# A change to a kernel

A Trainium2 kernel in raw Bass. Each change is traced through the code before it is run; then its result is given, and at the end why.

## The inputs

From the reference program:

~~~python
D_MODEL = 1024
BATCH = 1
SEQ = 1024
DEPTH = 1
DEC_BATCH = 8
DEC_SEQ = 4
PAST_LEN = 512
PAGE_SIZE = 128
N_META = 16
MIX_WIDTH = D_MODEL
POOL_WIDTH = MIX_WIDTH // 2
POOL_WINDOWS = (2, 4, 8, 16)
POOL_GROUP = POOL_WIDTH // len(POOL_WINDOWS)
POOL_HIST = max(POOL_WINDOWS) - 1
ATTN_WIDTH = MIX_WIDTH - POOL_WIDTH
HEAD_DIM = 64
N_HEADS = ATTN_WIDTH // HEAD_DIM
SB_BLOCK = 128
SB_BIAS_HI = -2.0
SB_BIAS_LO = -9.0
N_GROUPS = 4
EXPERTS_PER_GROUP = 8
N_EXPERTS = N_GROUPS * EXPERTS_PER_GROUP
TOP_K = 2
D_EXPERT = D_MODEL // 2
MOE_BLOCK = 64
EPS = 1e-6
kernel_name = 'hymba_pool_stickbreak_hmoe_step'
_drawn_inputs = setup_inputs
def setup_inputs(seed: int = 0) -> dict:
    key = jax.random.key(seed)
    ks = jax.random.split(key, 24)
    f32 = jnp.float32
    n_pages = PAST_LEN // PAGE_SIZE
    n_used = DEC_BATCH * n_pages
    n_phys = n_used + n_used // 4
    nrm = lambda k, shape, s: jax.random.normal(k, shape, f32) * s
    page_table = jax.random.permutation(ks[5], n_phys)[:n_used].reshape(DEC_BATCH, n_pages).astype(jnp.int32)
    sb_bias = jnp.broadcast_to(jnp.linspace(SB_BIAS_HI, SB_BIAS_LO, N_HEADS, dtype=f32), (DEPTH, N_HEADS)) + nrm(ks[20], (DEPTH, N_HEADS), 0.05)
    return {
        'x_prompt': nrm(ks[0], (BATCH, SEQ, D_MODEL), 1.0),
        'x_sample': nrm(ks[1], (DEC_BATCH, DEC_SEQ, D_MODEL), 1.0),
        'cache_k': nrm(ks[2], (DEPTH, n_phys, PAGE_SIZE, N_HEADS, HEAD_DIM), 1.0),
        'cache_v': nrm(ks[3], (DEPTH, n_phys, PAGE_SIZE, N_HEADS, HEAD_DIM), 1.0),
        'state_pool': nrm(ks[4], (DEPTH, DEC_BATCH, POOL_HIST, POOL_WIDTH), 1.0),
        'page_table': page_table,
        'meta_tokens': nrm(ks[6], (N_META, D_MODEL), 1.0),
        'norm_mix': 1.0 + nrm(ks[7], (DEPTH, D_MODEL), 0.02),
        'w_in': nrm(ks[8], (DEPTH, D_MODEL, POOL_WIDTH + 3 * ATTN_WIDTH), D_MODEL ** -0.5),
        'g_q': 1.0 + nrm(ks[9], (DEPTH, HEAD_DIM), 0.02),
        'g_k': 1.0 + nrm(ks[10], (DEPTH, HEAD_DIM), 0.02),
        'sb_bias': sb_bias,
        'w_pool': nrm(ks[11], (DEPTH, len(POOL_WINDOWS), POOL_GROUP, POOL_GROUP), POOL_GROUP ** -0.5),
        'pool_scale': 1.0 + nrm(ks[12], (DEPTH, POOL_WIDTH), 0.02),
        'w_out': nrm(ks[13], (DEPTH, MIX_WIDTH, D_MODEL), MIX_WIDTH ** -0.5),
        'norm_ffn': 1.0 + nrm(ks[14], (DEPTH, D_MODEL), 0.02),
        'w_group': nrm(ks[15], (DEPTH, D_MODEL, N_GROUPS), D_MODEL ** -0.5),
        'w_expert': nrm(ks[16], (DEPTH, D_MODEL, N_EXPERTS), D_MODEL ** -0.5),
        'w_gate': nrm(ks[17], (DEPTH, N_EXPERTS, D_MODEL, D_EXPERT), D_MODEL ** -0.5),
        'w_up': nrm(ks[18], (DEPTH, N_EXPERTS, D_MODEL, D_EXPERT), D_MODEL ** -0.5),
        'w_down': nrm(ks[19], (DEPTH, N_EXPERTS, D_EXPERT, D_MODEL), D_EXPERT ** -0.5),
    }
def setup_inputs(seed=0):
    import zlib
    import numpy as np
    out = dict(_drawn_inputs(seed))
    spreads = {}
    factors = {'g_q': 23.775, 'pool_scale': 2.938, 'norm_ffn': 3.341}
    for name, (base, spread) in spreads.items():
        noise = np.random.default_rng([zlib.crc32(name.encode()), seed]).standard_normal(out[name].shape)
        drawn = base * np.exp(spread * noise) if base else spread * noise
        out[name] = __import__('jax').numpy.asarray(drawn.astype(out[name].dtype))
    for name, factor in factors.items():
        out[name] = (out[name] * factor).astype(out[name].dtype)
    return out
~~~

## The kernel

This version passes the check below. Parts that the changes do not touch are left out, as marked.

~~~python
import math
import concourse.bass as bass
from concourse import mybir
F32 = mybir.dt.float32
F32R = mybir.dt.float32r
I32 = mybir.dt.int32
U32 = mybir.dt.uint32
ACT = mybir.ActivationFunctionType
ALU = mybir.AluOpType
AXX = mybir.AxisListType.X
P = 128
D = 1024
# ... lines 13 to 15 left out
DB, DS = 8, 4
TS = DB * DS
T = TP + TS
NT = -(-T // P)
ROWS = [min(P, T - P * t) for t in range(NT)]
LAST = NT - 1
TAILP = TP - P * LAST
H, HD = 8, 64
# ... lines 24 to 30 left out
NPG = PAST // PAGE
EPS = 1e-6
CG = 256
# ... lines 34 to 37 left out
PIECES = [(0, 512), (512, 512), (1024, T - 1024)]
UCOLS = -(-T // 3)
UPIECES = [(UCOLS * i, min(UCOLS, T - UCOLS * i)) for i in range(3)]
NE, NGRP, EPG = 32, 4, 8
F = D // 2
FT = F // P
CAP = 96
OVB = 2 * T // CAP
NBLK = NE + OVB
NOVC = OVB + 3
NCOL = NE + NOVC
OVMAX = -(-T // CAP) - 1
# ... lines 50 to 56 stand in the diff
class Chain:
    def __init__(self, eng, sem):
        self.eng, self.sem, self.n = eng, sem, 0
    def done(self, ins):
        self.n += 1
        ins.then_inc(self.sem, 1)
        return self.n
    def settle(self):
        self.eng.wait_ge(self.sem, self.n)
    def link(self, ins):
        self.done(ins)
        self.settle()
def hybrid_step(nc, x_prompt, x_sample, cache_k, cache_v, state_pool, page_table, meta_tokens,
# ... lines 70 to 84 left out
    PAIR = 64
    PAIRED = PAIR + ROWS[-1]
    HI_COLS, GAP, LO_COLS = slice(0, ROWS[-1]), slice(ROWS[-1], PAIR), slice(PAIR, PAIRED)
# ... lines 88 to 121 left out
    rs, at = place("rs", [P, 2], F32, at)
# ... lines 123 to 125 left out
    lo_sum, _ = place("lo_sum", [ROWS[-1], 2 * CG], F32, at_c)
# ... lines 127 to 160 left out
    NVS = 2
# ... lines 162 to 193 left out
    xmid, at_e = place("xmid", [P, NT, D], F32, at_q)
    w_part = 4 * KT * CG
    OCOLS = [(0, CG), (CG, 2 * CG), (3 * CG, CG)]
    NO = len(OCOLS)
    at_o = [at_m + 512, at_e, at_m + 512 + w_part]
    wo_raw = [place(f"wo_raw{n}", [P, KT, OCOLS[n][1]], F32, at_o[n])[0] for n in range(NO)]
# ... lines 200 to 202 left out
    for n in range(1, NO):
        for lst, nm in ((wo_hi, "wo_hi"), (wo_lo, "wo_lo")):
            tns, at = place(f"{nm}{n}", [P, KT, OCOLS[n][1]], F32R, at)
# ... lines 206 to 216 left out
    xg, xeT, yo = [], [], []
    at = at_e + size
    for i in range(2):
        tns, at = place(f"xg{i}", [P, D], F32, at)
        xg.append(tns)
# ... lines 222 to 242 left out
    gffn, at = place("gffn", [P, D], F32, at_u)
    nT = [place(f"nT{i}", [P, KT, P], F32, at_e + 4 * D * i)[0] for i in range(2)]
# ... lines 245 to 258 left out
    def slot_tables(q):
        lo, n = BATCHES[q][0], BATCHES[q][1] - BATCHES[q][0]
        if q < 2:
            return row_oh[:, :, 0:n, :], rhs[:, :, 0:n, :]
        at = lo - BATCHES[2][0]
        return late_oh[:, :, at:at + n, :], late_rhs[:, :, at:at + n, :]
    (before, ones, io_row, io4, io8, jt, tok, io_slot, gmx, goh, gex, gw, oh, mx, gt, rk, rsum, eb, bsum) = table(at_a, at_ss, (
        ("before", [P, P], F32), ("ones", [P, P], F32), ("io_row", [P, P], F32), ("io4", [P, NGRP], F32),
        ("io8", [P, EPG], F32), ("jt", [P, OVMAX], F32), ("tok", [P, NT], F32), ("io_slot", [P, CAP], F32), ("gmx", [P, NT], F32),
        ("goh", [P, NT, NGRP], F32), ("gex", [P, NT, NGRP], F32), ("gw", [P, NT], F32), ("oh", [P, 2, NT, EPG], F32),
        ("mx", [P, 2, NT], F32), ("gt", [P, 2, NT], F32), ("rk", [P, 2, NT], F32),
        ("rsum", [P, NT], F32), ("eb", [P, NT, NE], F32), ("bsum", [P, NT, NE], F32)))
# ... lines 271 to 304 left out
    TAIL = units.index((LAST, 0))
    def o_ps(t):
        return bank[:, 6 + tiles.index(t) % 2, :].rearrange("p (c n) -> p c n", n=P)
# ... lines 308 to 367 left out
    def smp_out(part, g, rows):
        lo = PAIR * part + TAILP + SQ * DS * g
# ... lines 370 to 375 left out
    def sem(name):
        return nc.alloc_semaphore(name)
# ... lines 378 to 386 left out
    s_xs = sem("x_normed")
# ... lines 388 to 391 left out
    s_lt = sem("last_tile_low_products_copied")
# ... lines 393 to 442 left out
    s_qz = sem("q_spread")
    s_wold = [sem(f"w_out_loaded{n}") for n in range(NO)]
    s_woh = sem("w_out_hi_ready")
    s_wol = sem("w_out_lo_ready")
    s_xr = [sem(f"residual_loaded{t}") for t in range(NT)]
    s_wo = sem("w_out_product")
    s_xm = sem("residual_added")
    s_wr = sem("router_weights_loaded")
    s_wg = sem("router_gain_applied")
    s_tbl = sem("router_tables_ready")
# ... lines 453 to 458 stand in the diff
    s_lgp = sem("logits_product")
    s_lg = sem("logits_ready")
    s_nst = [sem(f"rows_stored{i}") for i in range(2)]
    s_yst = sem("residual_stored")
    s_gx = sem("group_shifted")
    s_ge = sem("group_exp")
    s_eb = sem("experts_marked")
    s_rkp = sem("ranks_product")
    s_ohr = sem("slot_one_hots")
    s_tbp = sem("tables_product")
# ... lines 469 to 504 left out
    def v_steps(t):
        return [steps.index(("v", half, t)) for half in range(2)]
# ... lines 507 to 509 left out
    ends = [steps.index(("v", 0, LAST)) + 1] + [NT * n for n in range(2, 7)] + [NS + NUS // 2, NS + NUS]
    wsteps = [(0, t) for t in tiles] + [(n, t) for t in range(NT) for n in (1, 2)]
    obank = [0, 1, 2, 3, 4, 5, 0, 1, 2, 3] + [s % 3 for s in range(9, len(wsteps) - 1)]
# ... lines 513 to 516 left out
    def tile_done(t):
        return wsteps.index((NO - 1, t)) + 1
    def out_ps(s):
        return bank[:, obank[s], 0:OCOLS[wsteps[s][0]][1]]
# ... lines 521 to 524 left out
    def norm_ps(t):
        return bank[:, 4:6, :].rearrange("p b (c n) -> p (b c) n", n=P)
    def wide_ps(s):
        return bank[:, (4, 5, 2, 3)[s - NS] if s < NS + 4 else 4 + (s - NS) % 2, :]
    def pool_ps(g, piece):
        n = [n for n, pieces in enumerate(pool_slots) if (g, piece) in pieces][0]
        at = ROWS[-1] * pool_slots[n].index((g, piece))
        turn = tiles.index(units[pool_from + n - 2][0])
# ... lines 533 to 535 left out
    k_scr = nc.dram_tensor("k_scr", [DB, NPG, PAGE, AW], F32).ap()
    v_scr = nc.dram_tensor("v_scr", [DB, NPG, PAGE, AW], F32).ap()
# ... lines 538 to 574 left out
    assert not {parts.index((NE - 1, j)) % NWS for j in range(3)} & set(OVER[0])
    def slot_of(b, i, j):
        return parts.index((b, j)) % NWS if type(b) is int else OVER[i][j]
# ... lines 578 to 587 left out
    def loaded(b, i, j):
        turns = {len([c for c in range(3 * NE) if c % NWS == n]) for n in OVER[i]}
        assert type(b) is int or len(turns) == 1
        return 16 * (parts.index((b, j)) // NWS + 1) if type(b) is int else 8 * (b - i) + 16 * (max(turns) + 1 - NE // 2)
# ... lines 592 to 613 left out
    with nc.allow_non_contiguous_dma(reason="small vectors and broadcasts"), blk as block:
        @block.sync
        def _(sp):
# ... lines 617 to 637 left out
            def copy_page(n):
                src, dst = ((cache_k, k_scr), (cache_v, v_scr))[n // (DB * NPG)]
                b, j = n // NPG % DB, n % NPG
                page = sp.value_load(pt_sb[0:1, b * NPG + j:b * NPG + j + 1], min_val=0, max_val=cache_k.shape[0] - 1)
                sp.dma_start(dst[b, j].rearrange("(a p) d -> a p d", a=1),
                             src[bass.ds(page, 1), :, :, :].rearrange("a p h d -> a p (h d)")).then_inc(s_cp, 16)
            def load_v_up(t):
                if t >= NVS:
                    sp.wait_ge(s_dv, t - NVS + 1)
                dst, loaded = v_up[t % NVS], s_vup[t % NVS]
                if t == 0:
                    sp.dma_start(dst[1:16, :], v_all[0:15, :]).then_inc(loaded, 16)
                    sp.dma_start(dst[16:P, :], v_all[15:P - 1, :]).then_inc(loaded, 16)
                elif t < LAST:
                    sp.dma_start(dst[:, :], v_all[P * t - 1:P * t + P - 1, :]).then_inc(loaded, 16)
                else:
                    sp.dma_start(dst[0:TAILP, :], v_all[P * t - 1:TP - 1, :]).then_inc(loaded, 16)
# ... lines 655 to 743 left out
            def load_w_out(n):
                lo, cols = OCOLS[n]
                sp.dma_start(wo_raw[n][:, :, :], w_out_v[:, :, lo:lo + cols]).then_inc(s_wold[n], 16)
# ... lines 747 to 756 left out
            for t in tiles:
                lo = P * t - META
                if t == 0:
                    sp.dma_start(xmid[0:META, 0, :], meta_tokens).then_inc(s_xr[t], 16)
                    sp.dma_start(xmid[META:P, 0, :], x_prompt[0, 0:P - META, :]).then_inc(s_xr[t], 16)
                elif t < LAST:
                    sp.dma_start(xmid[:, t, :], x_prompt[0, lo:lo + P, :]).then_inc(s_xr[t], 32)
                else:
                    sp.dma_start(xmid[0:TAILP, t, :], x_prompt[0, lo:SEQ, :]).then_inc(s_xr[t], 16)
                    sp.dma_start(xmid[TAILP:TAILP + TS, t, :],
# ... lines 767 to 770 left out
            sp.wait_ge(s_wo, NT)
            sp.dma_start(gffn[:, :], norm_ffn.to_broadcast([P, D])).then_inc(s_wr, 16)
# ... lines 773 to 775 left out
            def load_half(j, e, b, i, half):
                part = (gate_v, up_v, down_v)[j][slice(e, e + 1) if type(e) is int else bass.ds(e, 1)].rearrange("a p k f -> (a p) k f")
                dst = weights_of(b, i, j)
                h = dst.shape[1] // 2
                k = slice(h * half, h * half + h)
                sp.dma_start(dst[:, k, :], part[:, k, :]).then_inc(s_wl[slot_of(b, i, j)][half], 16)
# ... lines 782 to 804 left out
            for t in range(NT):
                r = ROWS[t]
                if t == LAST:
                    sp.wait_ge(s_wo, len(wsteps))
                    load_part(6)
                if t == 7:
                    sp.wait_ge(s_wo, tile_done(t))
                    load_part(4)
                sp.wait_ge(s_n2, t + 1)
                sp.dma_start(n_scr[row0(t):row0(t) + r, :], xg[t % 2][0:r, :]).then_inc(s_nst[t % 2], 16)
                sp.dma_start(y_all[row0(t):row0(t) + r, :], xmid[0:r, t, :]).then_inc(s_yst, 16)
                if t == LAST:
                    load_part(7)
                if t in (1, 3, 5):
                    sp.wait_ge(s_wo, tile_done(t))
                    load_part({1: 0, 3: 1, 5: 3}[t])
                if t in (3, 7):
                    sp.wait_ge(s_yst, 16 * (t + 1))
                    sp.wait_ge(s_n2T, t + 1)
# ... lines 824 to 827 left out
            sp.wait_ge(s_lgp, NT)
# ... lines 829 to 851 left out
        def _(pool):
# ... lines 853 to 893 left out
            def diff(g):
# ... lines 895 to 900 left out
                while n < w:
                    dst, dsts = wsum[k % 2], wsmall[k % 2]
                    chain.done(pool.tensor_tensor(dst[:, 2 * n - 1:16 + TP], src[:, 2 * n - 1:16 + TP],
                                                  src[:, n - 1:16 + TP - n], ALU.add))
                    chain.done(pool.tensor_tensor(dsts[:, :, 2 * n - 1 + 1:20], srcs[:, :, 2 * n - 1 + 1:20],
                                                  srcs[:, :, n:20 - n], ALU.add))
                    chain.settle()
                    src, srcs, n, k = dst, dsts, 2 * n, k + 1
# ... lines 909 to 924 left out
            pool.wait_ge(s_wo, NT)
# ... lines 926 to 943 left out
            def gather(b):
# ... lines 945 to 948 left out
                pool.indirect_dma_start(out=xg[i][0:CAP, :], out_offset=None, in_=n_scr,
                                        in_offset=bass.IndirectOffsetOnAxis(ap=rows_named(b, gidx), axis=0),
                                        bounds_check=T - 1, oob_is_err=False).then_inc(s_gl[i], 16)
            def scatter(b):
                pool.wait_ge(s_ya, copies(b))
                pool.wait_ge(s_yd, copies(b))
                if b >= NE:
                    pool.wait_ge(s_sx2, b - NE + 1)
                pool.indirect_dma_start(out=y_all,
                                        out_offset=bass.IndirectOffsetOnAxis(ap=rows_named(b, sidx), axis=0),
                                        in_=yo[b % 2][:, :], in_offset=None, compute_op=ALU.add,
                                        bounds_check=T - 1, oob_is_err=False).then_inc(s_sc, 16)
            def moved(b):
# ... lines 962 to 967 stand in the diff
            for b in range(3):
                gather(b)
            e = expert_of[NE - 1]
            for part in range(2):
                chain.link(pool.tensor_scalar(lidx[:, part:part + 1], tab[:, e:e + 1], 2.0, float(part), ALU.mult, ALU.add))
            for b in range(NE - 1):
                if b + 3 < NE:
                    gather(b + 3)
                scatter(b)
                if b < NE - 2:
# ... lines 978 to 980 left out
            def scatter_half(part):
                pool.wait_ge(s_ya, NE + part)
                pool.wait_ge(s_yd, NE + part)
                pool.indirect_dma_start(out=y_all.rearrange("t (h d) -> (t h) d", h=2),
                                        out_offset=bass.IndirectOffsetOnAxis(ap=lidx[:, part:part + 1].bitcast(U32), axis=0),
                                        in_=yo[1][:, DH * part:DH * part + DH], in_offset=None, compute_op=ALU.add,
# ... lines 987 to 1001 left out
        def _(act):
# ... lines 1003 to 1012 left out
            def root(i):
                act.wait_ge(s_ssq, i + 1)
                if i >= 2:
                    act.wait_ge(s_xs, i - 1)
                act.activation(rs[0:ROWS[i], i % 2:i % 2 + 1], ss[0:ROWS[i], i % 2:i % 2 + 1],
                               ACT.Sqrt, bias=eps_col[0:ROWS[i], 0:1], scale=1.0 / D).then_inc(s_rms, 1)
            def hi_rows(t):
                r = ROWS[t]
                act.wait_ge(s_xT, t + 1)
                last = act.activation(xh[:, :, row0(t):row0(t) + r], rows_ps(t)[:, :, 0:r], ACT.Copy)
                if t == LAST:
                    last = act.activation(x_pair[:, :, HI_COLS], rows_ps(t)[:, :, 0:r], ACT.Copy)
# ... lines 1025 to 1034 left out
            def split_hi(n, k=slice(0, KT)):
# ... lines 1036 to 1038 left out
                act.activation(w_hi[n % 2][:, k, :], w_raw[n % 2][:, k, :], ACT.Copy).then_inc(s_whi, 1)
# ... lines 1040 to 1044 left out
            act.activation(w_hi[0][:, 0:KT // 2, :], w_raw[0][:, 0:KT // 2, :], ACT.Copy).then_inc(s_whi, 1)
# ... lines 1046 to 1050 left out
            for s in range(NS + 4):
# ... lines 1052 to 1056 left out
                if s < NV:
# ... lines 1058 to 1062 left out
                    if t < LAST:
                        act.activation(vv[0:r, t, half * CG:half * CG + CG], proj_ps(s)[0:r, :], ACT.Copy).then_inc(s_v, 1)
                    else:
                        act.activation(sq[half][0:r, :], proj_ps(s)[PAIR:PAIR + r, :], ACT.Copy).then_inc(s_lt, 1)
                if 0 <= m < NQK:
# ... lines 1068 to 1073 left out
                    if steps[s][2] == LAST:
                        act.activation(sq[m % 2][0:r, :], proj_ps(s)[PAIR:PAIR + r, :], ACT.Copy).then_inc(s_lt, 1)
# ... lines 1076 to 1085 left out
                if 4 <= m < NQK + 4:
# ... lines 1087 to 1089 left out
                    dst = qT if kind == "q" else kT
                    act.activation(dst[:, 2 * half:2 * half + 2, row0(t):row0(t) + r],
                                   head_ps(m - 4)[:, :, 0:r], ACT.Copy).then_inc(s_ke, 1)
            def keep_head(u, a):
# ... lines 1094 to 1101 left out
                if u == TAIL:
                    bias = bias_tail[:, a:a + 1]
                    act.activation(keep_of(u, a)[:, 0:2 * 512], z_ps(a), ACT.Sigmoid, bias=bias, scale=-HD ** -0.5)
                    last = act.activation(keep_of(u, a)[:, 2 * 512:TP], z_tail_ps(a), ACT.Sigmoid, bias=bias,
                                          scale=-HD ** -0.5)
                else:
                    h = 2 * units[u][1] + a
                    last = act.activation(keep_of(u, a), z_ps(a)[:, 0:w], ACT.Sigmoid, bias=bias_bc[:, h:h + 1],
                                          scale=-HD ** -0.5)
# ... lines 1111 to 1113 left out
            act.activation(es[:, :, :, 1:16],
                           bank[:, 6, 0:NG * DB * HIST].rearrange("p (g b i) -> p g b i", g=NG, b=DB),
                           ACT.Copy).then_inc(s_uc, 1)
            for i, (g, piece) in enumerate(usteps):
# ... lines 1118 to 1122 left out
                if piece < 2:
                    act.activation(u_ext[:, g, 16 + lo:16 + lo + n], ps[:, 0:n], ACT.Copy).then_inc(s_uc, 1)
                else:
                    act.activation(u_ext[:, g, 16 + lo:16 + TP], ps[:, 0:TP - lo], ACT.Copy).then_inc(s_uc, 1)
                    act.activation(es[:, g, :, 16:20], ps[:, TP - lo:T - lo].rearrange("p (b j) -> p b j", j=DS),
                                   ACT.Copy).then_inc(s_uc, 1)
                    act.activation(us_cols[:, g, :], ps[:, TP - lo:T - lo], ACT.Copy).then_inc(s_uc, 1)
# ... lines 1130 to 1133 left out
            act.activation(up_rows[:, :], bank[0:TAILP, 6, :], ACT.Copy).then_inc(s_ur, 1)
            act.activation(us_rows[:, :], bank[0:TS, 7, :], ACT.Copy).then_inc(s_ur, 1)
            def keep_new(g):
# ... lines 1137 to 1139 left out
                act.activation(smp_keep[:, PAST:NKS], z_new_ps, ACT.Sigmoid, bias=bias_smp[:, 0:1],
                               scale=-HD ** -0.5).then_inc(s_sgn, 1)
            def keep_past(g):
# ... lines 1143 to 1145 left out
                act.activation(smp_keep[:, 0:PAST], z_past_ps, ACT.Sigmoid, bias=bias_smp[:, 0:1],
                               scale=-HD ** -0.5).then_inc(s_sgp, 1)
            def copy_keys(k, j):
# ... lines 1149 to 1152 left out
                act.activation(kTs[k % 2][:, j, :], bank[:, 4 + n % 2, :], ACT.Copy).then_inc(s_te, 1)
            def copy_sample_weights(g):
                for j in range(2):
# ... lines 1156 to 1159 left out
                    if j == 0:
                        act.activation(smp_wT[:, 0:NPG, :], t_ps(n), ACT.Copy).then_inc(s_te, 1)
                    else:
                        act.activation(smp_wT[0:ROWS[-1], NPG, :], t_ps(n)[0:ROWS[-1], 0, :], ACT.Copy).then_inc(s_te, 1)
            def copy_sample_o(g):
# ... lines 1165 to 1167 left out
                act.activation(o_sb[:, :], o_smp_ps, ACT.Copy).then_inc(s_os, 1)
            def hi_sample(g):
                n = ring_at["smp", g]
                act.wait_ge(s_t, turned("smp", g))
                for half in range(2):
                    rows = slice(64 * half, 64 * half + 64)
                    last = act.activation(smp_out(HI, g, rows), smp_in(n, half, rows), ACT.Copy)
                last.then_inc(s_osh, 1)
            def pooling_hi(n):
                act.wait_ge(s_cst2, 16 * NCONST)
                act.wait_ge(s_pm, pool_count(n))
                for g, piece in pool_slots[n]:
                    src = pool_ps(g, piece)
                    if piece < 2:
                        last = act.activation(cat[:, 4 * piece:4 * piece + 4, HI, g, :], src.rearrange("p (t n) -> p t n", n=P),
                                              ACT.Copy, scale=pscale[:, g:g + 1])
                    else:
                        last = act.activation(cat_tail[:, g, HI_COLS], src[:, 0:ROWS[-1]], ACT.Copy, scale=pscale[:, g:g + 1])
                last.then_inc(s_ph, 1)
            def copy_sums(u, js=range(9)):
                for j, group in enumerate(groups(u)):
# ... lines 1189 to 1200 left out
                    dst = qT_sum[u % 2][0:keys, a, c:c + many, :]
                    if len(group) == 2:
                        src = src.rearrange("p (a c) n -> p a c n", a=2)
                        dst = qT_sum[u % 2][0:keys, :, c:c + many, :]
                    act.activation(dst, src, ACT.Identity, bias=one_col[0:keys, 0:1], scale=-1.0).then_inc(s_te, 1)
            def hi_o(t):
# ... lines 1207 to 1209 left out
                act.activation(cat_tile(HI, t)[:, HP:KT, 0:r], o_ps(t)[:, :, 0:r], ACT.Copy).then_inc(s_oh, 1)
            def split_out_hi(n):
# ... lines 1212 to 1217 left out
                act.activation(wo_hi[n][:, :, :], wo_raw[n][:, :, :], ACT.Copy).then_inc(s_woh, 1)
            for i in range(NU + 3):
# ... lines 1220 to 1241 left out
                if i == 1:
                    copy_sums(0, range(2, 9))
                elif 1 < i <= NU:
                    copy_sums(i - 1)
                if 2 <= i < NU + 2 and i - 2 == last_unit(units[i - 2][0]):
                    hi_o(units[i - 2][0])
                if pool_slot(i) is not None:
                    pooling_hi(pool_slot(i))
                for g in range(NSG):
                    if i == smp_turn(g) + SUMMED_2:
# ... lines 1252 to 1265 stand in the diff
                lo, hi = BATCHES[q]
                act.wait_ge(s_gx, 2 * q + 1)
                act.activation(gex[:, lo:hi, :], gex[:, lo:hi, :], ACT.Exp).then_inc(s_ge, 1)
                act.wait_ge(s_gx, 2 * q + 2)
                act.activation(gt[:, 1, lo:hi], gt[:, 1, lo:hi], ACT.Exp).then_inc(s_ge, 1)
            def copy_turned(i):
                r = ROWS[i]
                act.wait_ge(s_n2T, i + 1)
                if i >= 2:
                    act.wait_ge(s_lgp, i - 1)
                act.activation(nT[i % 2][:, :, 0:r], norm_ps(i)[:, :, 0:r], ACT.Copy).then_inc(s_n2c, 1)
            def square_mid(t):
                r, c = ROWS[t], slice(t % 2, t % 2 + 1)
                act.wait_ge(s_xm, tile_done(t))
                if t >= 1:
                    act.wait_ge(s_ssq2, t)
                act.activation(junk2[0:r, :], xmid[0:r, t, :], ACT.Square, accum_out=ss[0:r, c]).then_inc(s_ssq2, 1)
            def root_mid(t):
                r, c = ROWS[t], slice(t % 2, t % 2 + 1)
                act.wait_ge(s_ssq2, t + 1)
                act.activation(rs[0:r, c], ss[0:r, c], ACT.Sqrt, bias=eps_col[0:r, 0:1],
                               scale=1.0 / D).then_inc(s_rms2, 1)
            for t in range(LAST):
                if t >= 1:
                    copy_turned(t - 1)
                square_mid(t)
                root_mid(t)
                if t == 5:
# ... lines 1294 to 1308 stand in the diff
                act.activation(xeT[i][:, 0:KT // 2, :], xT_ps[:, 0:KT // 2, 0:CAP], ACT.Copy).then_inc(s_xe, 1)
            def silu(b, i):
                act.wait_ge(s_gp, 8 * b + 8)
                since(act, s_h, b)
                act.activation(sgl[:, :, :], pair_ps(i)[:, :, up_first(b, i), :], ACT.Silu).then_inc(s_si, 1)
            def left_rows(b, i):
                act.wait_ge(s_dp, 8 * b + 8)
                if type(b) is not int:
                    act.wait_ge(s_gc, b - NE + 1)
                gates = gates_of(b, i)
                since(act, s_sc, 16 * b - 16 if type(b) is int else 16 * b)
                act.activation(yo[i][:, 0:512], y_left_ps, ACT.Copy, scale=gates)
                for g in range(2):
                    last = act.activation(yo[i][rows_of(g), DA:D], y_right_ps(g), ACT.Copy, scale=gates[rows_of(g), :])
                last.then_inc(s_ya, 1)
            def last_wide_rows(b):
                act.wait_ge(s_sc, 16 * b - 16)
                for part in range(2):
                    act.wait_ge(s_dp, 8 * b + 4 * part + 4)
                    act.activation(yo[1][:, DH * part:DH * part + DQ], last_wide_ps(part), ACT.Copy,
                                   scale=gates_of(b, 1)).then_inc(s_ya, 1)
# ... lines 1330 to 1352 left out
        def _(dve):
            chain = Chain(dve, s_dve)
            def norm_rows(i):
                r, c = ROWS[i], slice(i % 2, i % 2 + 1)
                dve.wait_ge(s_rms, i + 1)
                chain.link(dve.reciprocal(rs[0:r, c], rs[0:r, c]))
                dve.scalar_tensor_tensor(out=xt[i % 3][0:r, :], in0=xt[i % 3][0:r, :], scalar=rs[0:r, c],
                                         in1=gmix[0:r, :], op0=ALU.mult, op1=ALU.mult).then_inc(s_xs, 1)
# ... lines 1361 to 1380 left out
            def norm_heads(m):
# ... lines 1382 to 1385 left out
                chain.link(dve.reciprocal(hr[0:r, m % 2, :], hr[0:r, m % 2, :]))
# ... lines 1387 to 1403 left out
            for s in range(NS + 1):
# ... lines 1405 to 1410 left out
                if s < NS and steps[s][2] == LAST:
                    kind, half, r = steps[s][0], steps[s][1], ROWS[LAST]
                    if kind == "v":
                        dve.wait_ge(s_lt, half + 1)
                        dve.tensor_tensor(vv[0:r, LAST, half * CG:half * CG + CG], proj_ps(s)[0:r, :], sq[half][0:r, :],
                                          ALU.add).then_inc(s_v, 1)
                    else:
                        dve.wait_ge(s_lt, 2 + (m + 1) // NT)
                        dve.tensor_tensor(proj_ps(s)[0:r, :], proj_ps(s)[0:r, :], sq[m % 2][0:r, :], ALU.add).then_inc(s_ls, 1)
                if 0 <= m < NQK:
# ... lines 1421 to 1424 left out
                    dve.tensor_scalar(hs[0:r, m % 2, :], hs[0:r, m % 2, :], 1.0 / HD, EPS,
                                      ALU.mult, ALU.add).then_inc(s_hms, 1)
# ... lines 1427 to 1441 left out
            for g in range(NSG):
                chain.link(dve.tensor_scalar(pflt[:, 3:4], pflt[:, 1:2], float(DS), float(TAILP + DS * SQ * g), ALU.mult, ALU.add))
                chain.link(dve.tensor_tensor(pflt[:, 4:5], pflt[:, 3:4], pflt[:, 0:1], ALU.add))
# ... lines 1445 to 1447 left out
                chain.link(dve.tensor_scalar(smp_mask[:, g, :], smp_mask[:, g, :], -1.0, 1.0, ALU.mult, ALU.add))
            chain.link(dve.memset(bias_smp[:, :], 0.0))
            for h in range(H):
                chain.link(dve.tensor_scalar(pflt[:, 5:6], pflt[:, 2:3], float(h), None, ALU.is_equal))
                chain.link(dve.scalar_tensor_tensor(out=bias_smp[:, :], in0=pflt[:, 5:6], scalar=bias_bc[:, h:h + 1],
                                                    in1=bias_smp[:, :], op0=ALU.mult, op1=ALU.add))
# ... lines 1454 to 1456 left out
            dve.reciprocal(rcnt[:, :], rcnt[:, :]).then_inc(s_mask, 1)
            dve.wait_ge(s_mask, 2)
            def pool_lo(n):
                dve.wait_ge(s_ph, n + 1)
                for g, piece in pool_slots[n]:
# ... lines 1462 to 1465 left out
                    else:
                        src = src[:, 0:ROWS[-1]]
                        hi, lo = [cat_tail[:, g, cols] for cols in (HI_COLS, LO_COLS)]
# ... lines 1469 to 1520 left out
            def lo_o(t):
                r = P if t < LAST else TAILP
                dve.wait_ge(s_oh, tiles.index(t) + 1)
# ... lines 1524 to 1574 left out
            def mark(q):
                lo, hi = BATCHES[q]
                ts, n = slice(lo, hi), hi - lo
                if q == 0:
                    dve.wait_ge(s_tbl, 1)
                dve.wait_ge(s_lg, hi)
                group = goh[:, ts, :]
                first_best(group, gmx[:, ts], rsum[:, ts], lg[:, ts, 0:NGRP], io4, n, NGRP)
                dve.tensor_tensor(gex[:, ts, :], lg[:, ts, 0:NGRP], wide(gmx[:, ts], NGRP), ALU.subtract).then_inc(s_gx, 1)
                chain.link(dve.tensor_tensor(tmp32[:, 0:n, :].rearrange("p t (g e) -> p t g e", g=NGRP),
                                             lg[:, ts, NGRP:NGRP + NE].rearrange("p t (g e) -> p t g e", g=NGRP),
                                             by_group(group), ALU.mult))
                chain.link(dve.reduce_sum(le[:, 0:n, :], tmp32[:, 0:n, :].rearrange("p t (g e) -> p t e g", g=NGRP), axis=AXX))
                first_best(oh[:, 0, ts, :], mx[:, 0, ts], rsum[:, ts], le[:, 0:n, :], io8, n, EPG)
                chain.link(dve.scalar_tensor_tensor(out=le[:, 0:n, :], in0=oh[:, 0, ts, :], scalar=-3.0e38, in1=le[:, 0:n, :],
                                                    op0=ALU.mult, op1=ALU.add))
                first_best(oh[:, 1, ts, :], mx[:, 1, ts], rsum[:, ts], le[:, 0:n, :], io8, n, EPG)
                dve.tensor_tensor(gt[:, 1, ts], mx[:, 1, ts], mx[:, 0, ts], ALU.subtract).then_inc(s_gx, 1)
                for k in range(2):
                    chain.done(dve.tensor_tensor(ek[:, k, 0:n, :].rearrange("p t (g e) -> p t g e", g=NGRP),
                                                 by_expert(oh[:, k, ts, :]), by_group(group), ALU.mult))
                chain.settle()
                last = dve.tensor_tensor(eb[:, ts, :], ek[:, 0, 0:n, :], ek[:, 1, 0:n, :], ALU.add)
                for t in range(lo, min(hi, LAST)):
                    chain.link(last)
                    if t == 0:
                        last = dve.tensor_copy(bsum[:, 1, :], eb[:, 0, :])
                    else:
                        last = dve.tensor_tensor(bsum[:, t + 1, :], bsum[:, t, :], eb[:, t, :], ALU.add)
                last.then_inc(s_eb, 1)
            def place_slots(q):
                lo, hi = BATCHES[q]
                ts, n = slice(lo, hi), hi - lo
                dve.wait_ge(s_ge, 2 * q + 2)
                chain.link(dve.reduce_sum(gw[:, ts], gex[:, ts, :], axis=AXX))
                chain.link(dve.reciprocal(gw[:, ts], gw[:, ts]))
                chain.link(dve.tensor_scalar(gt[:, 0, ts], gt[:, 1, ts], 1.0, None, ALU.add))
                chain.link(dve.reciprocal(gt[:, 0, ts], gt[:, 0, ts]))
                chain.link(dve.tensor_tensor(gt[:, 0, ts], gt[:, 0, ts], gw[:, ts], ALU.mult))
                chain.link(dve.tensor_tensor(gt[:, 1, ts], gt[:, 1, ts], gt[:, 0, ts], ALU.mult))
                def each(ap, m):
                    return ap.rearrange("p k (t x) -> p k t x", x=1).to_broadcast([P, 2, n, m])
                dve.wait_ge(s_rkp, q + 1)
                if q == 1:
                    dve.wait_ge(s_tbp, 1)
                one_hot, named = slot_tables(q)
                ranks = rank_ps[:, 0:NE * n].rearrange("p (x t e) -> p x t e", x=1, e=NE).to_broadcast([P, 2, n, NE])
                chain.link(dve.tensor_tensor(prod[:, :, 0:n, :], ek[:, :, 0:n, :], ranks, ALU.mult))
                chain.link(dve.reduce_sum(rk[:, :, ts], prod[:, :, 0:n, :], axis=AXX))
                rows = tok[:, ts].rearrange("p (x t y) -> p x t y", x=1, y=1).to_broadcast([P, 2, n, NE])
                chain.done(dve.tensor_tensor(named[:, :, :, 0:NE], ek[:, :, 0:n, :], rows, ALU.mult))
                slots = io_slot[:, :].rearrange("p (x y s) -> p x y s", x=1, y=1).to_broadcast([P, 2, n, CAP])
                chain.done(dve.tensor_tensor(one_hot, slots, each(rk[:, :, ts], CAP), ALU.is_equal))
                chain.settle()
                dve.tensor_tensor(named[:, :, :, NE:2 * NE], ek[:, :, 0:n, :], each(gt[:, :, ts], NE), ALU.mult).then_inc(s_ohr, 1)
# ... lines 1630 to 1647 stand in the diff
                dve.tensor_scalar(lg[0:r, t, :], logit_ps(t)[0:r, :], rs[0:r, t % 2:t % 2 + 1], None, ALU.mult).then_inc(s_lg, 1)
            for s, (n, t) in enumerate(wsteps):
                if s in (2, 7):
# ... lines 1651 to 1657 stand in the diff
                    dve.wait_ge(s_xr[t], 32)
# ... lines 1659 to 1668 stand in the diff
                    if t in (3, 6):
                        mark(t // 3 - 1)
# ... lines 1671 to 1678 stand in the diff
            dve.wait_ge(s_rkp, len(BATCHES) + 1)
            chain.link(dve.tensor_tensor(cmp_[:, :, :], wide(count_ps, OVMAX), over(jt[:, :], NE), ALU.is_gt))
            chain.link(dve.reduce_sum(nov[:, :], cmp_[:, :, :], axis=AXX))
            chain.link(dve.tensor_tensor_scan(ovend[:, :], nov[:, :], nov[:, :], 0.0, ALU.add, ALU.bypass))
            chain.link(dve.tensor_tensor(ovst[:, :], ovend[:, :], nov[:, :], ALU.subtract))
            chain.link(dve.tensor_copy(ovm[0:1, OVB:OVB + 1], ovend[0:1, NE - 1:NE]))
            ends_ = ovend[0:1, :].rearrange("p (x e) -> p x e", x=1).to_broadcast([1, OVB, NE])
            blocks_ = io_row[0:1, 0:OVB].rearrange("p (o x) -> p o x", x=1).to_broadcast([1, OVB, NE])
            chain.link(dve.tensor_tensor(past[:, :, :], ends_, blocks_, ALU.is_le))
            chain.link(dve.reduce_sum(ovm[0:1, 0:OVB], past[:, :, :], axis=AXX))
            chain.link(dve.tensor_scalar(ovm[0:1, 0:OVB], ovm[0:1, 0:OVB], float(NE - 1), None, ALU.min))
# ... lines 1690 to 1752 left out
            def resume_dve():
# ... lines 1754 to 1764 left out
                chain.link(dve.scalar_tensor_tensor(out=all_(rw[:, :, :]), in0=bk[:, :], scalar=-float(CAP), in1=all_(rk[:, :, :]),
                                                    op0=ALU.mult, op1=ALU.add))
                chain.link(dve.tensor_tensor(ov[:, :], ov[:, :], bk[:, :], ALU.add))
                chain.link(dve.tensor_scalar(bk[:, :], bk[:, :], 0.0, None, ALU.is_gt))
                chain.link(dve.tensor_tensor(ov[:, :], ov[:, :], bk[:, :], ALU.mult))
                chain.link(dve.tensor_scalar(ov[:, :], ov[:, :], -1.0, None, ALU.add))
# ... lines 1771 to 1779 left out
                chain.done(dve.tensor_scalar(tab[:, NE:NCOL], ov_ps[:, 0:NOVC], float(T), None, ALU.add))
# ... lines 1781 to 1794 left out
        def _(pe):
            def transpose_x(t):
                r = ROWS[t]
                pe.wait_ge(s_xs, t + 1)
# ... lines 1799 to 1826 left out
            def project(s, ks=range(KT)):
                kind, half, t = steps[s]
                r, n = ROWS[t], order.index((kind, half))
# ... lines 1830 to 1866 left out
            def project_u(i):
                g, piece = usteps[i]
                s, n = NS + i, 6 + g // 2
                lo, cols = UPIECES[piece]
# ... lines 1871 to 1878 left out
                for k in range(KT):
                    for j, (a, b) in enumerate(((w_hi, xh), (w_hi, xl), (w_lo, xh))):
                        last = pe.matmul(wide_ps(s)[:, 0:cols], a[n % 2][:, k, c:c + P], b[:, k, lo:lo + cols],
# ... lines 1882 to 1889 left out
            def pooling_products(n):
                pe.wait_ge(s_cst2, 16 * NCONST)
                turn = tiles.index(units[pool_from + n - 2][0])
# ... lines 1893 to 1895 left out
                for g, piece in pool_slots[n]:
                    lo, cols = PIECES[piece]
                    pe.wait_ge(s_d, g + 1)
                    d = u_ext[:, g, 16 + lo:16 + lo + cols] if piece < 2 else d_tail[:, g, :]
                    pe.matmul(pool_ps(g, piece)[:, 0:cols], wp_sb[:, g, :], d, start=True, stop=True).then_inc(s_pm, 1)
            def scores(u):
# ... lines 1902 to 1917 left out
                else:
                    pe.wait_ge(s_ur, 2)
                    for a, lo, n in ((0, 1024, TAILP), (1, 1024, TAILP), (0, 0, 512), (0, 512, 512), (1, 0, 512), (1, 512, 512)):
                        for j in range(4):
                            h = 4 * a + j
                            rows, cols = slice(64 * (h % 2), 64 * (h % 2) + 64), slice(32 * j, 32 * j + 32)
                            z = z_tail_ps(a) if lo == 1024 else z_ps(a)[:, lo:lo + n]
                            last = pe.matmul(z[cols, :], qT[rows, h // 2, row0(LAST):row0(LAST) + TAIL_Q],
# ... lines 1926 to 2001 left out
            def sum_values(u, part):
# ... lines 2003 to 2006 left out
                if part == 0:
                    pe.wait_ge(s_te, copied("sum", u, len(groups(u)) - 1))
                    pe.wait_ge(s_dv, min(t + 1, NT))
                    turn = tiles.index(t)
# ... lines 2011 to 2035 left out
            def out_product(s, ks=range(KT)):
                n, t = wsteps[s]
# ... lines 2038 to 2042 left out
                if n == 0:
                    pe.wait_ge(s_ol, tiles.index(t) + 1)
                if ks[0] == 0 and s == [m for m, _ in wsteps].index(n):
                    pe.wait_ge(s_woh, n + 1)
                    pe.wait_ge(s_wol, n + 1)
                if ks[0] == 0 and bank_free(s):
                    pe.wait_ge(s_xm, bank_free(s))
                for k in ks:
                    if t == LAST:
                        for b in (wo_hi, wo_lo):
                            last = pe.matmul(out_ps(s)[0:PAIRED, :], cat_tail[:, k, :], b[n][:, k, :],
                                             start=(k == 0 and b is wo_hi), stop=(k == KT - 1 and b is wo_lo))
                        continue
                    for j, (a, b) in enumerate(((HI, wo_hi), (HI, wo_lo), (LO, wo_hi))):
                        last = pe.matmul(out_ps(s)[0:r, :], cat_tile(a, t)[:, k, 0:r], b[n][:, k, :],
                                         start=(k == 0 and j == 0), stop=(k == KT - 1 and j == 2))
                if KT - 1 in ks:
                    last.then_inc(s_wo, 1)
# ... lines 2061 to 2122 left out
            def logits(t):
                r = ROWS[t]
                pe.wait_ge(s_n2c, t + 1)
# ... lines 2126 to 2129 left out
                for k in range(KT):
                    last = pe.matmul(logit_ps(t)[0:r, :], nT[t % 2][:, k, 0:r], w_r[:, k, :],
                                     start=(k == 0), stop=(k == KT - 1))
                last.then_inc(s_lgp, 1)
            def transpose_mid(t):
                r = ROWS[t]
                pe.wait_ge(s_xm, tile_done(t))
                if t >= 1:
                    pe.wait_ge(s_n2c, t)
                for k in range(KT):
                    last = pe.transpose(norm_ps(t)[:, k, 0:r], xmid[0:r, t, k * P:(k + 1) * P], ident[0:r, 0:r])
                last.then_inc(s_n2T, 1)
            def ranks(q):
                lo, hi = BATCHES[q]
                pe.wait_ge(s_eb, q + 1)
                if q == 0:
                    pe.wait_ge(s_tbl, 1)
                    pe.wait_ge(s_xm, max(s for s in range(len(wsteps)) if obank[s] == 3) + 1)
                if q >= 1:
                    pe.wait_ge(s_ohr, q)
                for t in range(lo, hi):
                    r, out = ROWS[t], rank_ps[:, NE * (t - lo):NE * (t - lo + 1)]
                    last = pe.matmul(out, before[0:r, :], eb[0:r, t, :], start=True, stop=(t == 0))
                    if t > 0:
                        last = pe.matmul(out, ones[:, :], bsum[:, t, :], start=False, stop=True)
                last.then_inc(s_rkp, 1)
# ... lines 2156 to 2158 left out
            def tables(q):
                lo, hi = BATCHES[q]
                pe.wait_ge(s_ohr, q + 1)
                one_hot, named = slot_tables(q)
                for t in range(lo, hi):
                    for k in range(2):
                        r = ROWS[t]
                        last = pe.matmul(tab_ps, one_hot[0:r, k, t - lo, :], named[0:r, k, t - lo, :],
                                         start=(t == 0 and k == 0), stop=(t == LAST and k == 1))
                last.then_inc(s_tbp, 1)
            for s in range(2, len(wsteps) - 2):
                out_product(s)
                n, t = wsteps[s]
                if n == 1 and t >= 1:
                    transpose_mid(t - 1)
                if n == NO - 1 and t >= 1:
                    logits(t - 1)
                    if t == 5:
                        ranks(0)
                    if t == 6:
                        tables(0)
                    if t == 7:
                        ranks(1)
            def keep_warm(n):
                for _ in range(n):
                    pe.matmul(bank[:, 4, 0:P], ident[:, :], ident[:, :], start=True, stop=True)
            s = len(wsteps) - 2
            out_product(s, range(0, 1))
            transpose_mid(LAST - 1)
            out_product(s, range(1, 3))
# ... lines 2189 to 2203 stand in the diff
                pe.wait_ge(s_gl[i], gathered)
                if not (type(b) is int and b == 0):
                    pe.wait_ge(s_xe, b)
                    pe.wait_ge(s_xc, b)
                for k in range(KT):
                    last = pe.transpose(xT_ps[:, k, 0:CAP], xg[i][0:CAP, k * P:(k + 1) * P], ident[0:CAP, 0:CAP])
                last.then_inc(s_xt, 1)
            def turns(b, i):
                return 16 * (b // 2 + 1) if type(b) is int else 8 * (b - i) + 16
            def gate_up_product(b, i, half):
                if half == 0:
# ... lines 2215 to 2324 left out
~~~

## The check

Each version is built for the chip and then run in the instruction-level simulator with its race detector on. The run must end, and the outputs must be finite and agree with the reference within bounds. A version can fail by a data race, a semaphore race, a deadlock, NaN or inf, wrong values, a read of memory that it has not written, or a refusal by the build. The simulator fills memory that was never written with NaN and refuses most reads of bytes that still belong to an earlier tile.

## Change 1, to the kernel above

~~~diff
--- before.py
+++ after.py
@@ -50,7 +50,7 @@
 NCONST = 3
 SPREAD_ROWS = 16
 START_WARM = 16
-BATCHES = [(0, 3), (3, 6), (6, LAST), (LAST, NT)]
+BATCHES = [(0, 3), (3, 6), (6, NT)]
 NB = max(hi - lo for lo, hi in BATCHES)
 def row0(t):
     return P * t
@@ -453,6 +453,8 @@
     s_zr = sem("last_logits_cleared")
     s_ssq2 = sem("sumsq2_ready")
     s_rms2 = sem("rms2_ready")
+    s_rn = sem("last_rows_norm_ready")
+    s_xs = sem("last_rows_scaled")
     s_n2 = sem("ffn_normed")
     s_n2T = sem("ffn_transposed")
     s_n2c = sem("ffn_copied")
@@ -962,6 +964,10 @@
                 if b < NE - 3 or b >= NE:
                     pool.wait_ge(s_gl[(b + 3) % 2], 16 * ((b + 3) // 2 + 1))
                 pool.wait_ge(s_sc, scatters(b))
+            r = ROWS[LAST]
+            pool.wait_ge(s_xs, 1)
+            pool.tensor_tensor(xg[0][0:r, :].rearrange("r (k p) -> r k p", p=P), xg[0][0:r, :].rearrange("r (k p) -> r k p", p=P),
+                               gffn[0:r, :].rearrange("r (p k) -> r k p", p=P), ALU.mult).then_inc(s_n2, 1)
             for i in range(2):
                 pool.wait_ge(s_nst[i], 16 * len(range(i, NT, 2)))
             pool.wait_ge(s_yst, 16 * NT)
@@ -1252,14 +1258,6 @@
                         copy_sample_o(g)
                 if i == smp_turn(NSG - 1) + 2:
                     split_out_hi(0)
-            def low_products(n):
-                r, cols = ROWS[LAST], OCOLS[n][1]
-                s = wsteps.index((n, LAST))
-                act.wait_ge(s_wo, s + 1)
-                if n >= 1:
-                    act.wait_ge(s_xm, wsteps.index((n - 1, LAST)) + 1)
-                act.activation(lo_sum[:, 0:cols], out_ps(s)[PAIR:PAIR + r, :], ACT.Copy).then_inc(s_lt, 1)
-            low_products(0)
             for n in range(1, NO):
                 split_out_hi(n)
             def exps(q):
@@ -1294,15 +1292,19 @@
                     exps(0)
                 if t == 7:
                     exps(1)
+            def scale_last_rows():
+                r = ROWS[LAST]
+                act.wait_ge(s_rn, 1)
+                act.wait_ge(s_nst[0], 16 * (LAST // 2))
+                act.activation(xg[0][0:r, :].rearrange("r (k p) -> r p k", p=P),
+                               xmid[0:r, LAST, :].rearrange("r (p k) -> r p k", p=P), ACT.Copy,
+                               scale=rs[0:r, 0:1]).then_inc(s_xs, 1)
             copy_turned(LAST - 1)
-            low_products(1)
-            exps(2)
-            low_products(2)
             act.activation(hr[:, 0, 0:1], one_col[:, :], ACT.Sqrt)
             square_mid(LAST)
-            copy_turned(LAST)
             root_mid(LAST)
-            exps(3)
+            scale_last_rows()
+            exps(2)
             def block_left(b, i):
                 act.wait_ge(s_xt, b + 1)
                 since(act, s_gp, 8 * b - 8)
@@ -1630,18 +1632,25 @@
             def norm_scale(t):
                 r = ROWS[t]
                 c = slice(t % 2, t % 2 + 1)
-                if t == LAST:
-                    place_slots(2)
                 if t == 0:
                     dve.wait_ge(s_wr, 64)
                     dve.wait_ge(s_zr, 1)
                 dve.wait_ge(s_rms2, t + 1)
+                if t == LAST:
+                    dve.reciprocal(rs[0:r, c], rs[0:r, c]).then_inc(s_rn, 1)
+                    dve.wait_ge(s_rn, 1)
+                    return
                 chain.link(dve.reciprocal(rs[0:r, c], rs[0:r, c]))
                 if t >= 2:
                     dve.wait_ge(s_nst[t % 2], 16 * (t // 2))
                 rows = [a.rearrange("r (p k) -> r p k", p=P) for a in (xmid[0:r, t, :], gffn[0:r, :])]
                 dve.scalar_tensor_tensor(out=xg[t % 2][0:r, :].rearrange("r (k p) -> r p k", p=P), in0=rows[0],
                                          scalar=rs[0:r, c], in1=rows[1], op0=ALU.mult, op1=ALU.mult).then_inc(s_n2, 1)
+            def turn_copied():
+                r = ROWS[LAST]
+                dve.wait_ge(s_n2T, NT)
+                dve.wait_ge(s_lgp, LAST - 1)
+                dve.tensor_copy(nT[LAST % 2][:, :, 0:r], norm_ps(LAST)[:, :, 0:r]).then_inc(s_n2c, 1)
             def scale_logits(t):
                 r = ROWS[t]
                 dve.wait_ge(s_lgp, t + 1)
@@ -1651,7 +1660,6 @@
                     split_out_lo({2: 1, 7: 2}[s])
                 if (n, t) == (1, LAST):
                     scale_logits(LAST - 1)
-                    mark(2)
                 r = ROWS[t]
                 lo, cols = OCOLS[n]
                 if n == 0:
@@ -1659,10 +1667,11 @@
                 dve.wait_ge(s_wo, s + 1)
                 dst = xmid[0:r, t, lo:lo + cols]
                 if t == LAST:
-                    dve.wait_ge(s_lt, 6 + n + 1)
-                    chain.link(dve.tensor_tensor(dst, dst, lo_sum[:, 0:cols], ALU.add))
+                    chain.link(dve.tensor_tensor(dst, out_ps(s)[PAIR:PAIR + r, :], dst, ALU.add))
                 dve.tensor_tensor(dst, out_ps(s)[0:r, :], dst, ALU.add).then_inc(s_xm, 1)
                 if n == NO - 1:
+                    if t == LAST:
+                        turn_copied()
                     norm_scale(t)
                     if 1 <= t < LAST:
                         scale_logits(t - 1)
@@ -1671,8 +1680,8 @@
                     if t in (5, 7):
                         place_slots((t - 5) // 2)
             scale_logits(LAST)
-            mark(3)
-            place_slots(3)
+            mark(2)
+            place_slots(2)
             dve.wait_ge(s_tbp, len(BATCHES))
             dve.tensor_scalar(tab[:, 0:NE], tab_ps[:, 0:NE], float(T), None, ALU.add).then_inc(s_ix, 1)
             chain.link(dve.tensor_copy(gtab[:, 0:NE], tab_ps[:, NE:2 * NE]))
@@ -2189,15 +2198,13 @@
             logits(LAST - 1)
             out_product(s, range(3, KT))
             out_product(s + 1)
-            ranks(2)
+            tables(1)
             transpose_mid(LAST)
             logits(LAST)
-            tables(1)
+            keep_warm(18)
+            ranks(2)
+            keep_warm(8)
             tables(2)
-            keep_warm(8)
-            ranks(3)
-            keep_warm(5)
-            tables(3)
             counts()
             keep_warm(10)
             def transpose_block(b, i, gathered):
~~~

### Trace

1. The diff, hunk by hunk.
- `BATCHES` goes from four entries to three; the last is (6, NT).
- Two semaphores are added: `s_rn`, and `s_xs = sem("last_rows_scaled")`.
- Pool: one `tensor_tensor` is added on `xg[0]` and `gffn`, behind `s_xs >= 1`, with an increment of `s_n2`.
- ACT: `low_products` and its three calls are removed, with their `s_wo`, `s_xm` waits and `s_lt` increments. `scale_last_rows` is added, `copy_turned(LAST)` is dropped, and `exps(2)` is moved to the end.
- DVE: `norm_scale(LAST)` only forms the reciprocal into `rs`. `turn_copied` is added. The low product is read straight from PSUM. `mark` and `place_slots` end at 2.
- PE: `tables(1)` moves ahead, `ranks(2)` follows `logits(LAST)`, and `ranks(3)`, `tables(3)` disappear.

2. Sizes. `store` rows in `SEQ` 1024 plus 16 meta give TP = 1040, so T = 1072, NT = 9, LAST = 8, `ROWS[-1]` = 48, TAILP = 16. `NB` was 3 and stays 3. For q = 2, `slot_tables` takes lo = 6, at = 0, n = 3. The allocation of `late_oh` is left out, so its width cannot be checked. `rank_ps` uses 3*32 columns, as it does for q = 0.

3. Do the router batches still count out? `ranks(0..2)` give `s_rkp` 3, and `len(BATCHES) + 1` is 4. The body of `counts()` is left out, but the same +1 served four batches. `tables(0..2)` give `s_tbp` 3, which is what DVE awaits. `tables` stops at t == LAST, k == 1, which q = 2 reaches. `mark(2)` writes `bsum` 7 and 8 through `min(hi, LAST)` = 8, so `ranks(2)` finds `bsum[:, 8]`. Counts agree.

4. Does the tail form a cycle? DVE finishes s = 26 and raises `s_xm` to 27. PE runs `tables(1)`, needing `s_ohr >= 2`, which `place_slots(1)` gave at t = 7. `transpose_mid(8)` needs `s_xm` 27 and `s_n2c` 8. `turn_copied` waits `s_n2T >= 9` and `s_lgp >= 7`, then raises `s_n2c` to 9, and `logits(8)` runs. DVE's `norm_scale(8)` waits `s_rms2 >= 9` from `root_mid(8)`, which needs nothing later. `scale_logits(8)` waits `s_lgp` 9, `mark(2)` raises `s_eb` to 3, `ranks(2)` follows, and ACT's `exps(2)` waits `s_gx` 5 and 6. ACT's `scale_last_rows` before it needs only `s_rn` 1 and `s_nst[0] >= 64`, four stores for t = 0, 2, 4, 6. No cycle.

5. Removed ACT copies. DVE now reads `out_ps(s)[PAIR:PAIR + r, :]`, partitions 64 to 111 of PSUM, with an SBUF second input at partition 0. That is one PSUM input, which the Trainium skill permits for a Vector instruction, and fp32 in both. It comes after `dve.wait_ge(s_wo, s + 1)`, and the link settles before the second add. `s_lt` 7 to 9 have no printed waiter left. Clean.

6. `keep_warm(18)` writes bank 4, part of `norm_ps`. `logits(LAST)` waited on `s_n2c >= 9`, so `turn_copied` has finished reading. Closed by that wait.

7. The new name. Is `s_xs` free? The kernel already has `s_xs = sem("x_normed")` near line 378, in the same function, earlier than the new line. The engine bodies are closures made after both assignments, so each use of `s_xs` resolves to the second semaphore. The older users are:
- DVE `norm_rows`: `... op1=ALU.mult).then_inc(s_xs, 1)`, once per row tile, nine tiles by PE's `pe.wait_ge(s_xs, t + 1)`.
- ACT `root`: `act.wait_ge(s_xs, i - 1)` for i >= 2.
Those still match each other. PE reaches 9 at most, all long before ACT's new increment, so the first phase works unchanged.

8. Pool's new wait by hand. `pool.wait_ge(s_xs, 1)` is meant to hold Pool until `scale_last_rows`. The first `norm_rows` raises the semaphore to 1 in the opening phase, and it stands at 9 by the end of the projections. When Pool arrives the wait passes at once; ACT's increment only takes it from 9 to 10. So nothing orders Pool's instruction after ACT's write of `xg[0]`.

9. Could another Pool wait close the gap? The printed one before it is `pool.wait_ge(s_wo, NT)`, `s_wo >= 9`. Lines 926 to 943 are left out; they stand before the gather and scatter definitions, and the unchanged router start-up on PE and DVE needs `s_tbl` and probably the gain work from there. The later waits `s_nst`, `s_yst` come after the new instruction. Nothing printed ties Pool to `s_rn` or to the last tile.

10. Consequence on `xg[0]`. Pool reads and rewrites rows 0 to 47 around the time of `s_wo` 9 and later. DVE writes `xg[0]` in `norm_scale` for t = 0, 2, 4, 6, after `s_rms2 >= t + 1` and, from t = 2, after `s_nst[0] >= 16 * (t // 2)`. `tile_done(0)` = 11, so the first such write comes close to Pool's arrival. SP reads `xg[0]` for `n_scr`. No DVE or SP wait names Pool's instruction before these accesses in a way that orders them, and Pool waits on none of them. At the end ACT writes `xg[0]`, also unordered with Pool.

11. Other effects. Pool's `.then_inc(s_n2, 1)` lands early among DVE's eight. SP's `sp.wait_ge(s_n2, t + 1)` can then be met by Pool's increment instead of DVE's, so a store can leave before its rows exist. That is a semaphore race as well, raised only on completion of the instruction that already collided. If Pool arrives before `norm_scale(0)`, its read meets the bytes of an older tensor in that region.

12. Weighing. The rebinding of `s_xs` is certain on every schedule. Its first effect is the unordered Pool access of `xg[0]` against DVE's write, which is a data race. The `s_n2` semaphore race follows from the same instruction, and a stale read is possible depending on arrival. The forecast is failure, first as a data race on `xg[0]`.

Verdict before the run: it fails with a data race (chance of passing: 3 in 100).

### Result

The version read memory that it had not written, or went out of bounds.

~~~text
RuntimeError: Attempt to read data for sbuf tensor xg0_136 (id: 93) accessed memory that's potentially conflicting with
  - wo_lo0_130 (line 81, 
~~~

## Trying a fix

Steps 7 and 8 found the rebound `s_xs`; step 11 named the read shown here. The accessed tensor is `xg0_136` (id 93), and the bytes still belong to `wo_lo0_130` (line 81); the message is cut after that. The second semaphore needs its own name.

~~~diff
--- before.py
+++ after.py
@@ -455,5 +455,5 @@
     s_rms2 = sem("rms2_ready")
     s_rn = sem("last_rows_norm_ready")
-    s_xs = sem("last_rows_scaled")
+    s_lrs = sem("last_rows_scaled")
     s_n2 = sem("ffn_normed")
     s_n2T = sem("ffn_transposed")
@@ -966,5 +966,5 @@
                 pool.wait_ge(s_sc, scatters(b))
             r = ROWS[LAST]
-            pool.wait_ge(s_xs, 1)
+            pool.wait_ge(s_lrs, 1)
             pool.tensor_tensor(xg[0][0:r, :].rearrange("r (k p) -> r k p", p=P), xg[0][0:r, :].rearrange("r (k p) -> r k p", p=P),
                                gffn[0:r, :].rearrange("r (p k) -> r k p", p=P), ALU.mult).then_inc(s_n2, 1)
@@ -1299,5 +1299,5 @@
                 act.activation(xg[0][0:r, :].rearrange("r (k p) -> r p k", p=P),
                                xmid[0:r, LAST, :].rearrange("r (p k) -> r p k", p=P), ACT.Copy,
-                               scale=rs[0:r, 0:1]).then_inc(s_xs, 1)
+                               scale=rs[0:r, 0:1]).then_inc(s_lrs, 1)
             copy_turned(LAST - 1)
             act.activation(hr[:, 0, 0:1], one_col[:, :], ACT.Sqrt)
~~~

Pool now waits for ACT's write of `xg[0]`, which follows `s_rn` and `s_nst[0] >= 64`. Its `s_n2` increment therefore comes after DVE's eight and is the ninth. The semaphore count is unchanged, and `x_normed` keeps its own users. The risk is in the three-batch tail: left-out widths of the late tables, or regions once ordered by the removed `low_products` waits. The printed orders hold, so passing is likely. Chance of passing: 85 in 100.

The patched version passed the check.

The run confirms that one new name for the second semaphore, at its three places, is enough; the patched version was not run on a chip. The printed part of the message names no instruction. That the refused read was Pool's is inferred from the code: SP's first read of `xg[0]` waits for an `s_n2`, which only Pool's instruction or a write by DVE raises. The patch cures the fault: Pool now waits for ACT's write. It gives up no part of the change and adds no order beyond the intended one. The three-batch tail passed with it, but no run tested those hunks alone.

## Why change 1 failed

A name that the engine bodies read resolves to its last binding, because the bodies are built after both assignments; this follows from the printed code. A wait for at least a count, on a semaphore that an earlier phase has already raised that far, holds nothing back.

Before the change the name was bound once, and DVE itself wrote the last tile's rows in `norm_scale(LAST)`, so no Pool instruction stood between that write and the store.

A chip would be harmed too (not run). By the code, Pool's early `s_n2` plus DVE's eight make 9. SP's `sp.wait_ge(s_n2, t + 1)` for the last tile can then pass before ACT's scaling. Nothing multiplies those rows by `gffn` after ACT writes them.

The trace in hindsight. Steps 7 and 8 found the cause exactly. Step 12 went wrong in ranking: it put first "the unordered Pool access of `xg[0]` against DVE's write" and called the stale read only "possible depending on arrival".

It assumed without counting that DVE's write would already exist. Step 10 itself had `tile_done(0)` = 11 against Pool's printed gate `s_wo >= 9`. DVE's write also needs the `s_xm` 11 add, `square_mid(0)`, `root_mid(0)` and a reciprocal. Two further products and that whole chain make Pool's early arrival the likelier order, and its first act is a read of bytes nobody has written as `xg0`. The left-out Pool lines leave the arrival time open, so this was a likelihood and not a proof.

Step 11 named the second fault, Pool's early increment of `s_n2`. The patched version does not have it, since `s_lrs` holds Pool back. That step missed a further consequence: ACT's rows for the last tile never get their gain, whether SP stores them or leaves before they are written.

To carry over. When a change adds a semaphore under a name that an earlier phase already uses, take its value from that phase at the new wait. Then ask whether the released instruction reads its buffer before the first write in that buffer's current life, before ranking the outcome as a race.
